# A change to a kernel

A Trainium2 kernel in Tile. Each change is traced through the code before it is run; then its result is given, and at the end why.

## The inputs

From the reference program:

~~~python
D_MODEL = 1024
BATCH = 1
SEQ = 512
DEPTH = 2
N_MIXERS = 3
MEM_LEN = 256
DA_HEADS = 8
DA_HEAD_DIM = 64
DA_QBLOCK = 128
ROPE_THETA = 10000.0
POOL_WINDOWS = (2, 4, 8, 16)
POOL_GROUPS = len(POOL_WINDOWS)
POOL_GROUP_DIM = D_MODEL // POOL_GROUPS
RET_HEADS = 4
RET_QK_DIM = D_MODEL // RET_HEADS
RET_V_DIM = 2 * RET_QK_DIM
RET_CHUNK = 128
XA_HEADS = 4
XA_HEAD_DIM = D_MODEL // XA_HEADS
D_FF = 2816
DEEPNORM_ALPHA = (2 * DEPTH) ** 0.25
DEEPNORM_BETA = (8 * DEPTH) ** -0.25
LN_EPS = 1e-5
N_DA = len(range(0, DEPTH, N_MIXERS))
N_POOL = len(range(1, DEPTH, N_MIXERS))
N_RET = len(range(2, DEPTH, N_MIXERS))
kernel_name = "hybrid_diffattn_pool_retention_deepnorm"
_drawn_inputs = setup_inputs
def setup_inputs(seed: int = 0) -> dict:
    key = jax.random.key(seed)
    ks = jax.random.split(key, 24)
    f32 = jnp.float32
    D, F = D_MODEL, D_FF
    nrm = lambda k, shape, std: jax.random.normal(k, shape, f32) * std
    x = nrm(ks[0], (BATCH, SEQ, D), 1.0)
    mem = nrm(ks[1], (BATCH, MEM_LEN, D), 1.0)
    offset = jax.random.randint(ks[2], (BATCH, 1), 0, 4096, dtype=jnp.int32)
    positions = (jnp.arange(SEQ, dtype=jnp.int32)[None, :] + offset).astype(jnp.int32)
    ffn_w_in = nrm(ks[3], (DEPTH, 2, D, 2 * F), D ** -0.5)
    ffn_w_out = nrm(ks[4], (DEPTH, 2, F, D), F ** -0.5 * DEEPNORM_BETA)
    ln_g = 1.0 + nrm(ks[5], (DEPTH, 4, D), 0.02)
    ln_b = nrm(ks[6], (DEPTH, 4, D), 0.02)
    da_w_qkv = nrm(ks[7], (N_DA, D, 3 * DA_HEADS * 2 * DA_HEAD_DIM), D ** -0.5)
    da_w_o = nrm(ks[8], (N_DA, DA_HEADS * 2 * DA_HEAD_DIM, D),
                 (DA_HEADS * 2 * DA_HEAD_DIM) ** -0.5 * DEEPNORM_BETA)
    da_lam_q = nrm(ks[9], (N_DA, 2, DA_HEAD_DIM), 0.1)
    da_lam_k = nrm(ks[10], (N_DA, 2, DA_HEAD_DIM), 0.1)
    da_subln_g = 1.0 + nrm(ks[11], (N_DA, 2 * DA_HEAD_DIM), 0.02)
    pool_w = nrm(ks[12], (N_POOL, POOL_GROUPS, POOL_GROUP_DIM, POOL_GROUP_DIM),
                 POOL_GROUP_DIM ** -0.5 * DEEPNORM_BETA)
    pool_b = nrm(ks[13], (N_POOL, POOL_GROUPS, POOL_GROUP_DIM), 0.02)
    pool_scale = 1.0 + nrm(ks[14], (N_POOL, D), 0.02)
    ret_w_qkvg = nrm(ks[15], (N_RET, D, 2 * RET_HEADS * RET_QK_DIM + 2 * RET_HEADS * RET_V_DIM),
                     D ** -0.5)
    ret_w_o = nrm(ks[16], (N_RET, RET_HEADS * RET_V_DIM, D),
                  (RET_HEADS * RET_V_DIM) ** -0.5 * DEEPNORM_BETA)
    xa_wq = nrm(ks[17], (DEPTH, D, D), D ** -0.5)
    xa_wkv = nrm(ks[18], (DEPTH, D, 2 * D), D ** -0.5)
    xa_wo = nrm(ks[19], (DEPTH, D, D), D ** -0.5 * DEEPNORM_BETA)
    return {"x": x, "mem": mem, "positions": positions,
            "ffn_w_in": ffn_w_in, "ffn_w_out": ffn_w_out, "ln_g": ln_g, "ln_b": ln_b,
            "da_w_qkv": da_w_qkv, "da_w_o": da_w_o, "da_lam_q": da_lam_q,
            "da_lam_k": da_lam_k, "da_subln_g": da_subln_g,
            "pool_w": pool_w, "pool_b": pool_b, "pool_scale": pool_scale,
            "ret_w_qkvg": ret_w_qkvg, "ret_w_o": ret_w_o,
            "xa_wq": xa_wq, "xa_wkv": xa_wkv, "xa_wo": xa_wo}
def setup_inputs(seed=0):
    import zlib
    import numpy as np
    out = dict(_drawn_inputs(seed))
    spreads = {}
    factors = {'da_lam_q': 8.0, 'da_subln_g': 23.537, 'pool_b': 4.029, 'pool_scale': 25.197}
    for name, (base, spread) in spreads.items():
        noise = np.random.default_rng([zlib.crc32(name.encode()), seed]).standard_normal(out[name].shape)
        drawn = base * np.exp(spread * noise) if base else spread * noise
        out[name] = __import__('jax').numpy.asarray(drawn.astype(out[name].dtype))
    for name, factor in factors.items():
        out[name] = (out[name] * factor).astype(out[name].dtype)
    return out
~~~

## The kernel

This version passes the check below. Parts that the changes do not touch are left out, as marked.

~~~python
import math
from contextlib import ExitStack, contextmanager, nullcontext
import numpy as np
import concourse.bass as bass
import concourse.tile as tile
from concourse import mybir
F32 = mybir.dt.float32
F32R = mybir.dt.float32r
I32 = mybir.dt.int32
AF = mybir.ActivationFunctionType
ALU = mybir.AluOpType
AX = mybir.AxisListType
PSUM = bass.MemoryType.PSUM
P = 128
D = 1024
S = 512
NT = S // P
KC = D // P
DFF = 2816
FC = DFF // P
DEPTH = 2
MEM = 256
ALPHA = (2 * DEPTH) ** 0.25
EPS = 1e-5
DA_H = 8
DA_DK = 64
XA_H = 4
WINDOWS = (2, 4, 8, 16)
LAM_INIT = 0.8 - 0.6 * math.exp(-0.3 * 0)
NEG = -float(2.0**100)
BAND = P + 16
V_FIRST, LEAD, GAP = 6, 6000, 900
W_SC, W_T, W_O, W_E = (1.1, 1.4, 1.8, 2.2), (0.5, 0.7, 0.9, 1.1), (0.4, 0.8, 0.6, 1.1), (0.6, 0.8)
LT, LO, LS = 2, 3, 4
HALVES = (slice(0, DA_DK), slice(DA_DK, P))
FFN_TURNS = (((0, 1, 2), ()), ((3, 4), (0, 1)), ((5, 6), (2, 3)), ((7, 8), (4, 5)), ((9, 10), (6, 7)))
FFN_LAST = (8, 9, 10)
GATES = {"xa": (1, 2)}
LAST = ((0, 0), (0, 1), (1, 0), (1, 1), (0, 2), (1, 2), (0, 3), (1, 3))
TURNS = ((1, 2), (0, 3))
APART, ROUND, LINE = 64, 512, 0
INV_FREQ_BITS = (
# ... lines 43 to 47 left out
def _two_pi_pieces():
    two_pi = 2.0 * math.pi
    pieces, rest = [], two_pi
    for bits in (11, 11, 11):
        e = math.floor(math.log2(abs(rest)))
        unit = 2.0 ** (e - bits + 1)
        c = math.floor(rest / unit) * unit
        pieces.append(c)
        rest -= c
    pieces.append(rest)
    return pieces
# ... lines 59 to 74 left out
WAIT = object()
def drain(units):
    for _ in units:
        pass
class Trunk:
    def __init__(self, tc, a, out, upto=8):
        self.tc, self.nc, self.a, self.out, self.upto = tc, tc.nc, a, out, upto
        self.side, self.late, self.gates = [], [], []
    def split(self, hi, lo, src):
        return (
            self.nc.scalar.copy(hi, src),
            self.nc.vector.tensor_sub(lo, src, hi.bitcast(F32)),
        )
    def split_scaled(self, hi, lo, src, scale):
        self.nc.scalar.activation(hi, src, AF.Copy, scale=scale)
        self.nc.vector.scalar_tensor_tensor(
            lo, src, scale, hi.bitcast(F32), ALU.mult, ALU.subtract
        )
    def act(self, tag, shape=(P, S), dtype=F32R):
        return self.phase[tag].tile(list(shape), dtype, tag=tag, name=tag, bufs=self.bufs[tag])
    def pair(self, tag, shape=(P, S)):
        return self.act(tag, shape), self.act(tag, shape)
    def pool(self, name, **k):
        return self.tc.tile_pool(name=name, bufs=1, reuse_waits="tile", **k)
    def pad(self, ctx, nbytes):
        if nbytes:
            pool = ctx.enter_context(self.pool("pad"))
            pool.tile([P, nbytes // 4], F32, tag="pad", name="pad")
    def to_x(self, ctx):
        self.pad(ctx, ROUND - APART)
    def to_w(self, ctx):
        self.pad(ctx, APART)
    @contextmanager
    def phase_pool(self, gain, spare, **bufs):
        self.gain, self.spare, self.bufs, self.phase = gain, spare, bufs, {}
        with ExitStack() as ctx:
            for t in bufs:
                if t == "_x":
                    self.to_x(ctx)
                else:
                    self.phase[t] = ctx.enter_context(self.pool(t))
            yield
    @contextmanager
    def stage_pools(self, w, raw, order):
        with ExitStack() as ctx:
            self.stage = {}
            for n in order:
                if n == order[0]:
                    self.to_w(ctx)
                if n == "mem":
                    self.to_x(ctx)
                self.stage[n] = ctx.enter_context(self.pool(n))
            self.banks = {n: ctx.enter_context(self.pool(n, space=PSUM)) for n in ("px", "py", "yz")}
            self.w_bufs, self.raw_bufs, self.aux_turn = w, raw, 0
            yield
    def raw_tile(self, shape, tag="raw"):
        return self.stage[tag].tile([P] + list(shape), F32, tag=tag, name=tag, bufs=self.raw_bufs[tag])
    def mm(self, name):
        return self.mmp.tile([P, S], F32, tag="mm", name=name)
    def aux(self, name, tag=None):
        if tag is None:
            tag = list(self.banks)[self.aux_turn % 3]
            self.aux_turn += 1
        return self.banks[tag].tile([P, S], F32, tag=tag, name=name, bufs=2)
    def small(self, tag, shape=(P, 2)):
        return self.smallp.tile(list(shape), F32, tag=tag, name=tag)
    def tmp(self, tag, shape=(P, S)):
        return self.act(tag, shape, F32)
    def mm3(self, out, w, x, start, stop, again=False):
        mm = self.nc.tensor.matmul
        mm(out, w[0], x[0], start=start, stop=False, skip_group_check=again)
        mm(out, w[0], x[1], start=False, stop=False, skip_group_check=again)
        self.last_mm = mm(out, w[1], x[0], start=False, stop=stop, skip_group_check=again)
        return 3 * max(107, out.shape[-1] * 0.42)
    def weave(self, main, side, gap, lead=0):
        self.clock, credit, weight = 0, -lead, 1.0
        for ns in main:
            self.clock += ns
            credit += ns
            while credit >= gap * weight:
                credit -= gap * weight
                weight = next(side, WAIT)
                if weight is WAIT:
                    credit, weight = 0, 1.0
                weight = weight or 1.0
        self.clock = float("inf")
        drain(side)
    def raw(self, shape, src):
        t = self.raw_tile(shape)
        self.nc.sync.dma_start(t, src)
        return t
    def raw_cols(self, w, c0, width=256):
        raw = self.raw_tile((8, 256))
        self.nc.sync.dma_start(
            raw[:, :, :width], w[:, c0 : c0 + width].rearrange("(k p) n -> p k n", p=P)
        )
        return raw
    def split_weights(self, hi, lo, src):
        if not self.gates:
            return self.split(hi, lo, src)
        gate = self.gates.pop(0)
        act, dve = self.turned if gate == NT and not self.late else self.ends[min(gate, NT - 1)]
        with self.tc.issue_after(act.ins):
            first = self.nc.scalar.copy(hi, src)
        with self.tc.issue_after(dve.ins):
            return first, self.nc.vector.tensor_sub(lo, src, hi.bitcast(F32))
    def hl(self, shape):
        return (
            self.stage["wh"].tile(shape, F32R, tag="wh", name="wh", bufs=self.w_bufs),
            self.stage["wl"].tile(shape, F32R, tag="wl", name="wl", bufs=self.w_bufs),
        )
    def load(self, shape, src, homes=None):
        t = homes.pop(0) if homes else self.raw_tile(shape)
        self.nc.sync.dma_start(t, src)
        return t
    def load_cols(self, w, c0, homes=None):
        cols = [w[:, c0 + j * P : c0 + (j + 1) * P] for j in range(2)]
        return [self.load([KC, P], c.rearrange("(k p) n -> p k n", p=P), homes) for c in cols]
    def load_wide(self, w, c0, homes=None):
        rows = [w[j * S : (j + 1) * S, c0 : c0 + 256] for j in range(2)]
        return [self.load([4, 256], r.rearrange("(k p) n -> p k n", p=P), homes) for r in rows]
    def halves(self, raw):
        w = self.hl(list(raw.shape))
        self.weight_splits.append(self.split_weights(w[0], w[1], raw))
        return w
    def halves_wide(self, raws):
        ws = [self.halves(raw) for raw in raws]
        return [(w[0][:, i], w[1][:, i]) for w in ws for i in range(4)]
    def cols(self, raw, j):
        w = self.hl([P, 8, P])
        self.split_weights(w[0], w[1], raw[:, :, j * P : (j + 1) * P])
        return w
    def raw_heads(self, w, c0):
        raw = self.raw_tile((2, KC, P))
        for j in range(2):
            c = c0 + j * P
            self.nc.sync.dma_start(raw[:, j], w[:, c : c + P].rearrange("(k p) n -> p k n", p=P))
        return raw
    def cols_rope(self, raw, j):
        nc = self.nc
        w = self.hl([P, 8, P])
        src = raw[:, j].rearrange("p k (m h q e) -> p (k m) q h e", m=2, h=2, q=2)
        hi, lo = (t.rearrange("p k (m q h e) -> p (k m) q h e", m=2, q=2, h=2) for t in w)
        nc.scalar.copy(hi, src)
        for q in range(2):
            nc.vector.tensor_sub(lo[:, :, q], src[:, :, q], hi[:, :, q].bitcast(F32))
        return w
    def wide(self, raw):
        got = []
        for j in range(0, 8, 4):
            t = self.hl([P, 4, 256])
            self.split_weights(t[0], t[1], raw[:, j : j + 4])
            got += [(t[0][:, i], t[1][:, i]) for i in range(4)]
        return got
    def rows(self, w, k0, kn, c0, homes=None):
        got = []
        for k in range(0, kn, 4):
            n = min(4, kn - k)
            r0 = (k0 + k) * P
            src = lambda j, n: w[r0 + j * P : r0 + (j + n) * P, c0 : c0 + S].rearrange(
                "(k p) n -> p k n", p=P
            )
            if self.raw_bufs["raw"] > 2:
                raws = [self.load([2, S], src(j, 2)) for j in range(0, n, 2)]
            else:
                raw = self.raw_tile((4, S))
                self.nc.sync.dma_start(raw[:, :n], src(0, n))
                raws = [raw[:, j : j + 2] for j in range(0, n, 2)]
            if homes:
                got += [home() for home in homes]
                for j, t in enumerate(got):
                    self.split(t[0], t[1], raws[j // 2][:, j % 2])
# ... lines 247 to 250 left out
    def xs(self, k, t0=0, t1=S):
        h, j = divmod(k, 4)
        return self.xh[h][:, j, t0:t1], self.xl[h][:, j, t0:t1]
    def project(self, out, w, parts=((0, S),)):
        for t0, t1 in parts:
            for k in range(KC):
                yield self.mm3(
                    out[:, t0:t1],
                    (w[0][:, k], w[1][:, k]),
                    self.xs(k, t0, t1),
                    start=k == 0,
                    stop=k == KC - 1,
                )
    def load_row(self, tag, row):
        if self.wide_gain:
            got = [self.tmp(tag, (P, D))]
        else:
            got = [self.tmp(tag) for _ in range(2)]
        n = D // len(got)
        for i, t in enumerate(got):
            src = row[None, i * n : (i + 1) * n]
            self.nc.sync.dma_start(t, src.to_broadcast([P, n]))
        return got
    def begin_ln(self, layer, i, scale):
        self.ln_scale, self.wide_gain = scale, self.gain[0] != "pooled"
        self.ln_gb = [
            self.load_row(tag, self.a[n][layer, i]) for tag, n in zip(self.gain, ("ln_g", "ln_b"))
        ]
        self.ends, self.adds, self.starts = [], {}, []
        self.ln_next = ("pool" if layer else "da", "xa", "ffn", "ffn")[i]
        self.next_gates = GATES.get(self.ln_next, ())
        self.ln_sums = [
            self.smallp.tile([P, 2], F32, tag=f"sums{t}", name="sums", bufs=1) for t in range(NT)
        ]
        self.last_ln = layer * 4 + i + 1 == self.upto
        self.make_xt = not self.last_ln and self.ln_next != "pool"
        if self.make_xt:
            self.new_xt()
    def ln_add(self, t, half, scale, ps):
        X = self.X[t][:, half * S : (half + 1) * S]
        self.adds[half, t] = self.nc.vector.scalar_tensor_tensor(
            X, X, scale, ps, ALU.mult, ALU.add, accum_out=self.ln_sums[t][:, half : half + 1]
        )
    def ln_token(self, t):
# ... lines 295 to 298 left out
        nc.vector.tensor_scalar(mean, s[:, 0:1], s[:, 1:2], -1.0 / D, ALU.add, ALU.mult)
        if self.last_ln or not self.wide_gain:
            cols = [slice(half * S, (half + 1) * S) for half in range(2)]
        else:
            cols = [slice(0, D)]
        if self.wide_gain:
            g, b = ([x[0][:, c] for c in cols] for x in (g, b))
        y = [X[:, c] for c in cols]
        if self.last_ln and t == NT - 1:
            y = [self.tmp(self.spare) for _ in range(2)]
# ... lines 309 to 313 left out
        nc.gpsimd.tensor_tensor(rstd, var, self.mhalf[:, 0:1], ALU.pow)
        for i, c in enumerate(cols):
            begin = nc.vector.scalar_tensor_tensor(y[i], X[:, c], mean, g[i], ALU.add, ALU.mult)
        for i, c in enumerate(cols):
            end = nc.vector.scalar_tensor_tensor(X[:, c], y[i], rstd, b[i], ALU.mult, ALU.add)
            if self.last_ln:
# ... lines 320 to 327 left out
    def summed(self, half, t, scale, ps):
        self.ln_add(t, half, scale, ps)
        if self.late and (half, t) in TURNS:
            self.turn_late(len(self.late) - 1)
        if half:
            self.ln_token(t)
    def turn_late(self, wait=0):
        while self.late[wait:]:
            t = self.late.pop(0)
            for half in range(2):
                self.turn(t, half)
    def new_xt(self):
        self.xh = [self.xtp.tile([P, 4, S], F32R, tag="xh", name="xh") for _ in range(2)]
        self.xl = [self.xtp.tile([P, 4, S], F32R, tag="xl", name="xl") for _ in range(2)]
        self.factors = self.factor_views()
    def turn(self, t, half, two_pass=None):
        pt = self.aux("pt", "px" if "ra" in self.stage else None).rearrange("p (c n) -> p c n", c=4)
        c0 = half * S
        with self.behind() if self.last_mm else nullcontext():
            self.transpose4(pt, [self.X[t][:, c0 + j * P : c0 + (j + 1) * P] for j in range(4)])
        o = slice(t * P, (t + 1) * P)
        if self.ln_next == "ffn":
            hi, lo = self.factors[half]
        else:
            hi, lo = self.xh[half], self.xl[half]
        self.turned = self.split(hi[:, :, o], lo[:, :, o], pt)
    def queue_behind(self, ins, first):
        info = mybir.DependencyInfo(mybir.DependencyClass.NoSync, mybir.DependencyReason.DATA)
        self.tc.add_manual_dep(ins.ins, first.ins.name, info, reason="queue_behind")
    def behind(self):
        return self.tc.issue_after(self.last_mm.ins)
    def transpose4(self, pt, blocks):
        for j, b in enumerate(blocks):
            self.nc.tensor.transpose(pt[:, j], b, self.ident)
    def to_tokens(self, parts, w, k0, kn, first, last, scale, homes=(None, None)):
        nc = self.nc
        ws = [None, None]
        for half, t in LAST if last else sorted(LAST):
            c, o = slice(half * S, (half + 1) * S), slice(t * P, (t + 1) * P)
            if t == 0:
                ws[half] = self.rows(w, k0, kn, half * S, homes[half])
            ps = self.mm("ps")
            for k in range(kn):
                h = parts[k]
                yield self.mm3(ps, (h[0][:, o], h[1][:, o]), ws[half][k], k == 0, k == kn - 1)
            if last:
                self.summed(half, t, scale if first else 1.0, ps)
            else:
                X = self.X[t][:, c]
# ... lines 377 to 379 left out
    def ffn(self, layer, j, ln, beside=None):
        w_in, w_out = self.a["ffn_w_in"][layer, j], self.a["ffn_w_out"][layer, j]
        self.seven_of, self.factors = {}, self.factor_tiles()
        def start(turn):
            ups, down = FFN_TURNS[turn]
            early = (2, 1, 1) if turn == 0 else (0, 0)
            got = [self.up(w_in, u, lane, early[lane]) for lane, u in enumerate(ups)]
            if down:
                got.append(self.down(down, w_out, 2.0 * ALPHA if down[0] == 0 else 1.0))
            for n, g in enumerate(got):
                next(g)
                if turn == n == 0 and self.load_rest:
                    self.load_rest.pop()()
            return got
        works = start(0)
# ... lines 395 to 407 left out
        next(second)
        n = len(FFN_TURNS)
        for turn in range(n):
            behind = turn == n - 1
            for step in range(1 if turn == 0 else 0, 9 if behind else 7):
# ... lines 413 to 418 left out
                if beside and step == turn + 2 == 2:
                    beside()
                for w in works[: None if not behind or step > 1 else -1]:
                    next(w, None)
            works = coming
        drain(works[0])
    def factor_views(self):
        views = [t.rearrange("p a (b n) -> p (a b) n", n=2 * P) for t in self.xh + self.xl]
        got = [v[:, i : i + 4] for v in views for i in (0, 4)]
        return list(zip(got[:4], got[4:]))
    def factor_tiles(self):
        new = lambda: [self.act("xe", (P, 4, 2 * P)) for _ in range(3)]
        return self.factor_views() + list(zip(new(), new()))
    def second_factors(self):
        nc, F, H = self.nc, self.factors, 2 * P
        s1, s2, a21, s3 = (self.tmp(f"b{i}", (P, 4, H)) for i in range(1, 5))
        def part(i, x, o=slice(0, H)):
            self.split(F[i][0][:, :, o], F[i][1][:, :, o], x)
        for t in (2, 3):
            o = slice(t % 2 * P, (t % 2 + 1) * P)
            pts = []
            for half in range(2):
                pt = self.aux("pt", (("py", "yz"), ("px", "py"))[t % 2][half])
                pt = pt.rearrange("p (c n) -> p c n", c=4)
                c0 = half * S
                with self.behind():
                    self.transpose4(pt, [self.X[t][:, c0 + j * P : c0 + (j + 1) * P] for j in range(4)])
                pts.append(pt)
            nc.scalar.copy(a21[:, :, o], pts[0])
# ... lines 448 to 451 left out
        raw = [self.tmp("hb", (P, 4, H)) for _ in range(2)]
# ... lines 453 to 464 left out
    def up(self, w, u, lane, early):
        nc, H = self.nc, 2 * P
        def source(row, col):
            c0 = (col - 1) * DFF + u * H
            return w[(row - 1) * S : row * S, c0 : c0 + H].rearrange("(k p) n -> p k n", p=P)
        def load(tag, *block):
            t = self.raw_tile((4, H), tag)
            nc.sync.dma_start(t, source(*block))
            return t
        def more(t, *block):
            nc.gpsimd.dma_start(t, source(*block), accum_op=ALU.add)
        def operand(raw):
            v = self.hl([P, 4, H])
            splits.append(self.split(v[0], v[1], raw))
            return v
        def product(ps, v, a, start=False):
            x = self.factors[a]
            for j in range(2):
                o = slice(j * P, (j + 1) * P)
                for k in range(4):
                    self.mm3(
                        ps[:, j], (v[0][:, k, o], v[1][:, k, o]), (x[0][:, k], x[1][:, k]),
                        start and j == k == 0, j == 1 and k == 3, True,
                    )
# ... lines 489 to 492 left out
        yz = "py" if third else "yz"
        ra = load("ra", 1, 1)
        rc = load("rc", 2, 1)
        yield
        v = operand(ra)
# ... lines 498 to 510 left out
        y = bank(self.aux("y", yz))
        product(y, v2 or operand(rc), 1, True)
        hr = self.tmp("hr", (P, 2, S))
        h1, h2 = hr[:, :, :H], hr[:, :, H:]
# ... lines 515 to 519 left out
        more(ra, 2, 2)
        rd = load("rc", 2, 2)
        p5 = sp()
        nc.scalar.copy(p5, z)
# ... lines 524 to 562 left out
    def down(self, pairs, w, scale):
        nc = self.nc
        r0 = pairs[0] * 2 * P
        rows = w[r0 : r0 + 4 * P].rearrange("(k c p) n -> p c k n", c=2, p=P)
        def load(i, c, half):
            t = self.tmp(f"b{i}", (P, 2, S))
            nc.sync.dma_start(t, rows[:, c - 1, :, (half - 1) * S : half * S])
            return t
        b11, b21, b12, b22 = load(1, 1, 1), load(2, 2, 1), load(3, 1, 2), load(4, 2, 2)
        yield
        hs = [self.seven_of[u] for u in pairs]
        def operand(raw):
            t = self.hl([P, 2, S])
            self.split(t[0], t[1], raw)
            return [(t[0][:, i], t[1][:, i]) for i in range(2)]
        def more(t, x):
            nc.vector.tensor_tensor(t, t, x, ALU.add)
        def product(ps, b, a, ws, start=False):
            o = slice(b * P, (b + 1) * P)
            for k in range(2):
                h, l = hs[k][a]
                self.mm3(ps, (h[:, o], l[:, o]), ws[k], start and k == 0, k == 1, not start)
        started = set()
        def add(ps, t, half):
            X = self.X[t][:, half * S : (half + 1) * S]
            by = 1.0 if (t, half) in started else scale
            started.add((t, half))
            op = ALU.subtract if half else ALU.add
            nc.vector.scalar_tensor_tensor(X, X, by, ps, ALU.mult, op)
        B = range(2)
# ... lines 593 to 636 left out
    def plain_down(self, w, layer, j, ln):
        tiles = [[self.raw_tile((2, S), t) for t in ("ra", "ra", "rc")]]
        tiles.append([self.tmp(t, (P, 2, S)) for t in ("b4", "b3", "b2")])
        for half in range(2):
            for t, u in zip(tiles[half], FFN_LAST):
                src = w[u * 2 * P : (u + 1) * 2 * P, half * S : (half + 1) * S]
                self.nc.sync.dma_start(t, src.rearrange("(c p) n -> p c n", p=P))
        yield
        if (layer, j) == (1, 0):
# ... lines 646 to 674 left out
    def rope_tables(self):
# ... lines 676 to 680 left out
        V = nc.vector
        V.tensor_copy(ang, pi32)
        V.tensor_scalar(ang, ang, self.rope[:, 0:1], None, ALU.mult)
        M = float(1.5 * 2**23)
        def rounded(dst, src, by):
            V.tensor_scalar(dst, src, float(np.float32(by)), M, ALU.mult, ALU.add)
            V.tensor_scalar(dst, dst, M, None, ALU.subtract)
        def less(m, c):
            V.scalar_tensor_tensor(r, m, -c, r, ALU.mult, ALU.add)
# ... lines 690 to 708 left out
    def lam(self):
# ... lines 710 to 715 left out
        d = self.ropep.tile([P, 2], F32, name="lam_d")
        nc.vector.tensor_reduce(d, lq, AX.X, ALU.add)
        nc.scalar.activation(d, d, AF.Exp)
        n = self.ropep.tile([P, 1], F32, name="nlam")
# ... lines 720 to 722 left out
    def da_values(self, h, vs):
        raw = self.raw_cols(self.a["da_w_qkv"][0], 2 * D + h * P)
        ws = self.wide(raw)
        for t in range(0, NT, 2):
            ps = self.mm("v").rearrange("p (t n) -> p t n", t=2)
            for i in range(2):
                o = (t + i) * P
                for k in range(KC):
                    yield self.mm3(ps[:, i], self.xs(k, o, o + P), ws[k], k == 0, k == KC - 1)
            self.turn_late()
            v = self.act("v", (P, 2, 2, 2, P))
# ... lines 734 to 736 left out
    def da_rope(self, ps):
        nc = self.nc
        t1, t2 = self.tmp("rt"), self.tmp("rt")
        nc.vector.stream_shuffle(t2, ps, [(i + 16) % 32 for i in range(32)])
        nc.vector.tensor_tensor(t1, ps, self.ropeC, ALU.mult)
        nc.gpsimd.tensor_tensor(t2, t2, self.ropeS, ALU.mult)
        nc.vector.tensor_tensor(t1, t1, t2, ALU.add)
        return t1
    def da_query(self, ps):
        nc, t = self.nc, self.da_rope(ps)
        got = [self.act("qk") for m in range(2)]
        scale = DA_DK**-0.5
        for m, q in enumerate(got):
            here, there = HALVES[m], HALVES[1 - m]
            nc.scalar.activation(q[here], t[here], AF.Copy, scale=scale)
            nc.vector.scalar_tensor_tensor(
                q[there], t[here], scale, q[here].bitcast(F32), ALU.mult, ALU.subtract
            )
        return got
    def da_key(self, ps):
        nc, t = self.nc, self.da_rope(ps)
        his, los = [self.act("qk") for m in range(2)], self.low_keys[len(self.heads) % 2]
        for m in range(2):
            here, there = HALVES[m], HALVES[1 - m]
            hi, lo = his[m], los[m]
            nc.scalar.copy(hi[here], t[here])
            nc.vector.tensor_sub(lo[here], t[here], hi[here].bitcast(F32))
            nc.scalar.copy(hi[there], hi[here].bitcast(F32))
        return his, los
# ... lines 766 to 787 left out
    def da_turn(self, st, i):
        pt = self.aux("pt").rearrange("p (c n) -> p c n", c=NT)
        p = st.pop(("p", i))
        self.transpose4(pt, [p[:, j * P : (j + 1) * P] for j in range(i + 1)])
        a = self.pair("a", (P, NT, P))
        self.split(a[0][:, : i + 1], a[1][:, : i + 1], pt[:, : i + 1])
        st["a", i] = a
    def da_out(self, st, i):
# ... lines 796 to 798 left out
        if i % 2 == 0:
            st["po"] = self.aux("po").rearrange("p (i s e) -> p i s e", i=2, s=2)
        a, o, po, mm = st.pop(("a", i)), st["o"], st["po"], nc.tensor.matmul
        for j in range(i + 1):
            v = st["v"][j][:, st["h"] % 2]
# ... lines 804 to 823 left out
    def da_scale(self, st):
        o, f = st["o"], st["f"]
        for i in range(NT):
            self.nc.scalar.activation(o[:, i], o[:, i], AF.Copy, scale=f[:, i : i + 1])
    def da_turn_out(self, st):
        pt, o = self.aux("pt"), st.pop("o")
        self.transpose4(pt.rearrange("p (c n) -> p c n", c=NT), [o[:, i] for i in range(NT)])
        hi, lo = self.pair("oT")
        self.split_scaled(hi, lo, pt, self.subg)
        return hi, lo
    def da_main(self):
        w, w_o = self.a["da_w_qkv"][0], self.a["da_w_o"][0]
        for n in range(0, DA_H, 2):
            vs = []
            if n < V_FIRST:
                yield from self.da_values(n, vs)
            rq, rk = self.raw_heads(w, n * P), self.raw_heads(w, D + n * P)
            for h in range(n, n + 2):
                q = self.mm("q")
                yield from self.project(q, self.cols_rope(rq, h % 2))
                q = self.da_query(q)
                k = self.mm("k")
                yield from self.project(k, self.cols_rope(rk, h % 2))
                k = self.da_key(k)
                sm = self.small("sd", (P, NT, 2))
# ... lines 849 to 852 left out
    def da_side(self):
        n = DA_H * NT
        for s in range(n + LS + 2):
            h, i = divmod(s, NT)
            if s < n:
                while h >= len(self.heads) or self.clock < self.heads[h][0] + LEAD:
                    yield WAIT
                self.da_scores(self.heads[h][1], i)
# ... lines 861 to 866 left out
            if 0 <= s - LO < n:
                while len(self.heads[h][1]["v"]) < NT:
                    yield WAIT
                self.da_out(self.heads[h][1], i)
# ... lines 871 to 879 left out
    def diff_attention(self, layer, ln):
        self.nlam = self.lam()
        self.low_keys = [self.pair("low") for i in range(2)]
        for pair in self.low_keys:
            for m, t in enumerate(pair):
                self.nc.gpsimd.memset(t[HALVES[1 - m]].bitcast(F32), 0.0)
        self.heads, self.oT = [], [None] * DA_H
        self.weave(self.da_main(), self.da_side(), GAP)
        self.begin_ln(layer, ln, 1.0)
        home = lambda tag: lambda: self.pair(tag)
        homes = [[home("qk")] * 4, [home("low"), home("low"), home("p"), home("p")]]
        drain(self.to_tokens(self.oT[4:], self.a["da_w_o"][0], 4, 4, False, True, ALPHA, homes))
    def pool_bands(self):
        nc, L = self.nc, self.layerp
        braw = self.tmp("hb", (P, 4, 2, BAND))
        nc.sync.dma_start(braw, self.a["band"])
        self.bandh, self.bandf = (L.tile([P, 4, BAND], F32R, name=n) for n in ("bandh", "bandf"))
        self.bandl = L.tile([P, 4, 16], F32R, name="bandl")
        nc.scalar.copy(self.bandh, braw[:, :, 0])
        nc.scalar.copy(self.bandf, braw[:, :, 1])
        nc.vector.tensor_sub(
            self.bandl, braw[:, :, 1, :16], self.bandf[:, :, :16].bitcast(F32)
        )
    def pool_weights(self):
        nc = self.nc
        w = self.a["pool_w"][0].rearrange("g k n -> (g k) n")
        rows = self.a["pool_b"].rearrange("l g c -> l (g c)")
        sc, self.shift = self.tmp("ps", (P, D)), self.tmp("ps", (P, D))
        nc.sync.dma_start(sc, self.a["pool_scale"].to_broadcast([P, D]))
        nc.sync.dma_start(self.shift, rows.to_broadcast([P, D]))
        nc.gpsimd.tensor_tensor(self.shift, self.shift, sc, ALU.mult)
        nc.gpsimd.tensor_scalar(self.shift, self.shift, 1.0 / ALPHA, None, ALU.mult)
        self.pool_w = self.load_wide(w, 0)
        for half, t in enumerate(self.pool_w):
            for g in range(2):
                r = t[:, 2 * g : 2 * g + 2]
                c0 = half * S + g * 256
                f = sc[:, None, c0 : c0 + 256].to_broadcast([P, 2, 256])
                nc.gpsimd.tensor_tensor(r, r, f, ALU.mult)
    def pool_mixer(self, layer, ln):
        nc = self.nc
        bandh, bandf, bandl = self.bandh, self.bandf, self.bandl
        self.new_xt()
        xs = [[], []]
        for t in range(NT):
            for half in range(2):
                j = 2 * (t % 2) + half
                x = self.xh[t // 2][:, j], self.xl[t // 2][:, j]
                self.split(x[0], x[1], self.X[t][:, half * S : (half + 1) * S])
                xs[half].append(x)
        pooled = []
        mm = nc.tensor.matmul
        yield
        self.pool_weights()
        for t in range(NT):
            nc.gpsimd.tensor_tensor(self.X[t], self.X[t], self.shift, ALU.add)
        for c in range(KC):
            g = c // 2
            half, o = c // 4, slice((c % 4) * P, (c % 4 + 1) * P)
            pp = self.aux("pp")
            with self.behind():
                for t in range(NT):
                    xh, xl = (x[:, o] for x in xs[half][t])
                    n = BAND if t < NT - 1 else P
                    out = pp[:, t * P : t * P + n]
                    m = (bandf if t == 0 else bandh)[:, g, :n]
                    mm(out, xh, m, start=t == 0, stop=False, skip_group_check=True)
                    if t == 0:
                        m0 = bandl[:, g]
                        mm(out[:, :16], xh, m0, start=False, stop=False, skip_group_check=True)
                    mm(out, xl, m, start=False, stop=t == NT - 1, skip_group_check=True)
            q = self.pair("pooled")
            self.split(q[0], q[1], pp)
            pooled.append(q)
            yield
        wg = self.halves_wide(self.pool_w)
        self.begin_ln(layer, ln, 1.0)
        for t in range(NT):
            o = slice(t * P, (t + 1) * P)
            for half in range(2):
                ps = self.aux("ps")
                for j in range(2):
                    g = half * 2 + j
                    for k in range(2):
                        q = pooled[2 * g + k]
                        self.mm3(
                            ps[:, j * 256 : (j + 1) * 256],
                            (q[0][:, o], q[1][:, o]),
                            wg[2 * g + k],
                            k == j == 0,
                            k == 1 and j == 1,
                            True,
                        )
                self.ln_add(t, half, ALPHA, ps)
                yield
            self.turn_late()
            self.ln_token(t)
    def turn_memory(self, tag):
        nc = self.nc
        src = self.a["mem"][0].rearrange("(m p) (h d) -> p m h d", p=P, h=2)
        raw = [[self.tmp(tag) for h in range(2)] for m in range(2)]
        for m in range(2):
            for h in range(2):
                nc.sync.dma_start(raw[m][h], src[:, m, h])
        self.memT = []
        for c in range(0, KC, 2):
            pt = self.aux("pt").rearrange("p (c m n) -> p c m n", c=2, m=2)
            for i in range(2):
                for m in range(2):
                    o = (c + i) % 4 * P
                    self.nc.tensor.transpose(pt[:, i, m], raw[m][c // 4][:, o : o + P], self.ident)
            t = self.mem_tile(c)
            self.split(t[:, 0], t[:, 1], pt.rearrange("p c m n -> p c (m n)"))
        self.stage["mem"].tile([P, (480 - LINE) // 4], F32, name="mempad")
    def mem_tile(self, c):
        t = self.stage["mem"].tile([P, 2, 2, MEM], F32R, name=f"mem{c}")
        self.memT += [(t[:, 0, i], t[:, 1, i]) for i in range(2)]
        self.mem_tiles.append(t)
        return t
    def keep_memory(self):
        self.kept = []
        for i, t in enumerate(self.mem_tiles):
            d = self.dramp.tile([P, 2, 2, MEM], F32, name=f"kept{i}")
            self.nc.sync.dma_start(d, t.bitcast(F32))
            self.kept.append(d)
    def load_memory(self):
        self.memT, self.mem_tiles = [], []
        for i, d in enumerate(self.kept):
            self.nc.gpsimd.dma_start(self.mem_tile(2 * i), d)
    def xa_kv(self, w, h, ahead=None):
        nc = self.nc
        rk, rv = ahead or (self.load_cols(w, h * 256), None)
        ps = self.mm("pk").rearrange("p (c n) -> p c n", c=2)
        for j in range(2):
            wk = self.halves(rk[j])
            for k in range(KC):
                yield self.mm3(
                    ps[:, j], (wk[0][:, k], wk[1][:, k]), self.memT[k], k == 0, k == KC - 1
                )
        kv = lambda: tuple(
            self.kvp.tile([P, 2, MEM], F32R, tag="kv", name="kv", bufs=8) for _ in range(2)
        )
        kt = kv()
        self.turn_late()
        self.split(kt[0], kt[1], ps)
        wv = self.halves_wide(rv or self.load_wide(w, D + h * 256))
        ps = self.mm("pv").rearrange("p (m n) -> p m n", m=2)
        for m in range(2):
            o = slice(m * P, (m + 1) * P)
            for k in range(KC):
                mt = self.memT[k]
                yield self.mm3(ps[:, m], (mt[0][:, o], mt[1][:, o]), wv[k], k == 0, k == KC - 1)
        v = kv()
        self.split(v[0], v[1], ps)
        return kt, v
    def xa_head(self, qs, kt, v):
        nc = self.nc
        pT = [self.pair("pT") for _ in range(2)]
        ps = []
        for tt in range(0, NT, 2):
            sc = self.aux("xs").rearrange("p (t n) -> p t n", t=2)
            for i in range(2):
                o = slice((tt + i) * P, (tt + i + 1) * P)
                for c in range(2):
                    q = qs[c]
                    self.mm3(
                        sc[:, i], (q[0][:, o], q[1][:, o]), (kt[0][:, c], kt[1][:, c]), c == 0, c == 1
                    )
            mx, sm, rc = self.small("mx"), self.small("sm"), self.small("rx")
            nc.vector.tensor_reduce(mx, sc, AX.X, ALU.max, negate=True)
            p = self.tmp("p", (P, 2, MEM))
            for i in range(2):
# ... lines 1052 to 1069 left out
        for c in range(2):
# ... lines 1071 to 1077 left out
            yield
    def early_kv(self, layer, heads, ahead):
        for h in range(heads):
            self.kv.append((yield from self.xa_kv(self.a["xa_wkv"][layer], h, ahead)))
            ahead = None
    def xa_main(self, layer):
        wq, wkv = self.a["xa_wq"][layer], self.a["xa_wkv"][layer]
        early = len(self.kv)
        for h in range(XA_H):
            if h >= len(self.kv):
                self.kv.append((yield from self.xa_kv(wkv, h)))
            kt, v = self.kv[h]
            qs = []
            ws = [self.halves(lo) for lo in self.load_cols(wq, h * 256)]
            ps = [self.mm("xq") for c in range(2)]
            for p in ((0, 2 * P), (2 * P, S)) if self.late else ((0, S),):
                for c in range(2):
                    yield from self.project(ps[c], ws[c], (p,))
                    self.turn_late(1 - c)
            for c in range(2):
                q = self.pair("q")
                self.split_scaled(q[0], q[1], ps[c], (D // XA_H) ** -0.5)
                qs.append(q)
            self.heads.append((self.clock, (qs, kt, v)))
            if 0 < early and h + early < XA_H:
                self.kv.append((yield from self.xa_kv(wkv, h + early)))
        yield from self.to_tokens(self.oT, self.a["xa_wo"][layer], 0, 4, True, False, ALPHA)
    def xa_side(self):
        for h in range(XA_H):
            while h >= len(self.heads) or self.clock < self.heads[h][0] + 3000:
                yield WAIT
            yield from self.xa_head(*self.heads[h][1])
    def cross_attention(self, layer, ln):
        bufs = dict(q=8, oT=10, gb=2)
        if layer == 0:
            self.kv = []
            mem = self.side_pool("mem")
            with self.xa_pools(4, ("wh", "wl", "raw")):
                self.stage["mem"] = mem
                with self.phase_pool(("gb", "gb"), "p", pT=6, p=4, kv=8, _x=0, **bufs):
                    self.kvp = self.phase["kv"]
                    self.mem_tiles = []
                    with self.tc.high_priority():
                        self.turn_memory("p")
                    self.xa(layer, ln)
            self.close_side()
        else:
            with self.later, self.phase_pool(("gb", "gb"), "p", pT=6, p=4, **bufs):
                self.xa(layer, ln)
    def xa(self, layer, ln):
        self.heads, self.oT = [], []
        self.weave(self.xa_main(layer), self.xa_side(), 2500)
        if layer == 0:
            self.keep_memory()
        self.begin_ln(layer, ln, 1.0)
        kv = lambda: tuple(self.kvp.tile([P, S], F32R, tag="kv", name="kv", bufs=8) for _ in range(2))
        homes = [[lambda: self.pair("q")] * 4, [kv] * 4]
        drain(self.to_tokens(self.oT[4:], self.a["xa_wo"][layer], 4, 4, False, True, ALPHA, homes))
    def run(self):
        tc, nc, a = self.tc, self.nc, self.a
        with ExitStack() as ctx:
            pool = lambda name, bufs, **k: ctx.enter_context(tc.tile_pool(name=name, bufs=bufs, **k))
            self.constp = pool("const", 1)
            self.tokp = pool("tok", 1)
# ... lines 1142 to 1147 left out
            c = lambda shape, name, dt=F32: self.constp.tile(shape, dt, name=name)
            self.X = [self.tokp.tile([P, D], F32, name=f"X{t}") for t in range(NT)]
            load_x = lambda t: nc.sync.dma_start(self.X[t], a["x"][0, t * P : (t + 1) * P, :])
            self.ident = c([P, P], "ident")
            nc.sync.dma_start(self.ident, a["ident"])
            load_x(0)
            load_x(1)
            self.load_rest = [lambda: (load_x(2), load_x(3))]
            self.mhalf = c([P, NT], "mhalf")
            nc.gpsimd.memset(self.mhalf, -0.5)
            self.new_xt()
            self.last_mm = self.begins = None
            self.late, self.ln_next = list(range(NT)), "ffn"
            stages = (self.ffn_first, self.mixer, self.cross_attention, self.ffn_second)
            for i in range(self.upto):
                layer, ln = divmod(i, 4)
                stages[ln](layer, ln)
    def side_pool(self, name):
        self.side.append(self.pool(name, side="right"))
        return self.side[-1].__enter__()
    def close_side(self):
        self.side.pop().__exit__(None, None, None)
    def ffn_pools(self):
        return self.stage_pools(4, dict(ra=4, rc=3), ("wh", "wl", "ra", "rc"))
    def da_pools(self):
        return self.stage_pools(5, dict(raw=2), ("wh", "wl", "raw"))
    def xa_pools(self, raw, order):
        return self.stage_pools(5, dict(raw=raw), order)
    def ffn_phase(self, **more):
        bufs = dict(b1=1, b3=1, b2=1, b4=1, _x=0, xe=6, hb=4, sp=4, ha=4, sr=1, hr=3)
        return self.phase_pool(("hr", "sr"), "sp", **bufs, **more)
    def ffn_first(self, layer, ln):
        with self.ffn_pools():
            if layer == 0:
                self.ropep = self.side_pool("rope")
                with self.ffn_phase():
                    self.ffn(layer, 0, ln, self.da_constants)
            else:
                self.layerp = self.side_pool("pool")
                with self.ffn_phase():
                    self.ffn(layer, 0, ln)
    def ffn_second(self, layer, ln):
        with self.ffn_pools(), self.ffn_phase():
            self.ffn(layer, 1, ln)
    def mixer(self, layer, ln):
        if layer == 0:
            bufs = dict(low=4, rt=2, a=4, p=4, o=1, qk=8, _x=0, v=4, oT=11)
            with self.da_pools(), self.phase_pool(("v", "v"), "rt", **bufs):
                self.diff_attention(layer, ln)
            self.close_side()
        else:
            w, before = self.a["xa_wkv"][layer], (self.adds, self.starts)
            self.later = ExitStack()
            self.later.enter_context(self.xa_pools(5, ("wl", "raw", "mem", "wh")))
            self.kvp = self.later.enter_context(self.pool("kv"))
            with self.phase_pool(("pooled", "pooled"), "sq", ps=2, pooled=20, sq=1):
                with self.tc.high_priority():
                    last = self.raw_tile((4, 256))
                    keys = self.load_cols(w, 0, [self.raw_tile((KC, P)) for j in range(2)])
                    self.load_memory()
                    ahead = keys, self.load_wide(w, D, [self.raw_tile((4, 256)), last])
                side = self.pool_mixer(layer, ln)
                next(side)
                self.kv, self.weight_splits = [], []
                self.weave(self.early_kv(layer, 2, ahead), side, 900, 10000)
            self.hold(*before)
            self.close_side()
    def hold(self, adds, starts):
        splits = self.weight_splits
        self.queue_behind(adds[1, 0], splits[1][1])
        self.queue_behind(starts[0][0], splits[1][0])
    def da_constants(self):
        nc, a = self.nc, self.a
        c = lambda shape, name, dt=F32: self.ropep.tile(shape, dt, name=name)
        self.rope = c([P, 2], "rope")
        nc.sync.dma_start(self.rope, a["rope"])
        self.ropeC, self.ropeS = c([P, S], "ropeC"), c([P, S], "ropeS")
        self.rope_tables()
        m = self.tmp("sp", (P, P))
        nc.sync.dma_start(m, a["mask"])
        self.maskr, self.identr = (c([P, P], n, mybir.dt.bfloat16) for n in ("maskr", "identr"))
        nc.vector.tensor_copy(self.maskr, m)
        nc.vector.tensor_copy(self.identr, self.ident)
        self.subg = c([P, 1], "subg")
        nc.sync.dma_start(self.subg, a["da_subln_g"].rearrange("a p -> p a"))
        nc.vector.tensor_scalar(self.subg, self.subg, 1.0 - LAM_INIT, None, ALU.mult)
_INS = [
    "x", "mem", "positions", "ffn_w_in", "ffn_w_out", "ln_g", "ln_b", "da_w_qkv", "da_w_o",
    "da_lam_q", "da_lam_k", "da_subln_g", "pool_w", "pool_b", "pool_scale",
    "xa_wq", "xa_wkv", "xa_wo",
]
def kernel(**inputs):
# ... lines 1240 to 1245 left out
    for name, a in given.items():
        a = np.ascontiguousarray(a)
        arrays[f"in_{name}_dram"] = a
        aps[name] = nc.dram_tensor(
            f"in_{name}_dram", a.shape, mybir.dt.from_np(a.dtype), kind="ExternalInput"
        ).ap()
    out = nc.dram_tensor("out_0_dram", (1, S, D), F32, kind="ExternalOutput").ap()
    with tile.TileContext(nc) as tc:
        Trunk(tc, aps, out[0]).run()
    r = _run(nc, [arrays], core_ids=[0])
    return r.results[0]["out_0_dram"]
~~~

## The check

Each version is built for the chip and then run in the instruction-level simulator with its race detector on. The run must end, and the outputs must be finite and agree with the reference within bounds. A version can fail by a data race, a semaphore race, a deadlock, NaN or inf, wrong values, a read of memory that it has not written, or a refusal by the build. The simulator fills memory that was never written with NaN and refuses most reads of bytes that still belong to an earlier tile. Tile gives a tile its slot at its first write; tiles of one tag take their slots in the order in which the code first writes them, while other ready work may be reordered; a deadlock over slots is found when the kernel is built.

## Change 1, to the kernel above

~~~diff
--- before.py
+++ after.py
@@ -183,16 +183,18 @@
             self.stage["wh"].tile(shape, F32R, tag="wh", name="wh", bufs=self.w_bufs),
             self.stage["wl"].tile(shape, F32R, tag="wl", name="wl", bufs=self.w_bufs),
         )
-    def load(self, shape, src, homes=None):
-        t = homes.pop(0) if homes else self.raw_tile(shape)
+    def load(self, shape, src, tag=None):
+        tag = tag or self.raw_order[self.raw_turn % len(self.raw_order)]
+        self.raw_turn += 1
+        t = self.raw_tile(shape, tag)
         self.nc.sync.dma_start(t, src)
         return t
-    def load_cols(self, w, c0, homes=None):
+    def load_cols(self, w, c0, tag=None):
         cols = [w[:, c0 + j * P : c0 + (j + 1) * P] for j in range(2)]
-        return [self.load([KC, P], c.rearrange("(k p) n -> p k n", p=P), homes) for c in cols]
-    def load_wide(self, w, c0, homes=None):
+        return [self.load([KC, P], c.rearrange("(k p) n -> p k n", p=P), tag) for c in cols]
+    def load_wide(self, w, c0, tag=None):
         rows = [w[j * S : (j + 1) * S, c0 : c0 + 256] for j in range(2)]
-        return [self.load([4, 256], r.rearrange("(k p) n -> p k n", p=P), homes) for r in rows]
+        return [self.load([4, 256], r.rearrange("(k p) n -> p k n", p=P), tag) for r in rows]
     def halves(self, raw):
         w = self.hl(list(raw.shape))
         self.weight_splits.append(self.split_weights(w[0], w[1], raw))
@@ -909,7 +911,7 @@
         nc.sync.dma_start(self.shift, rows.to_broadcast([P, D]))
         nc.gpsimd.tensor_tensor(self.shift, self.shift, sc, ALU.mult)
         nc.gpsimd.tensor_scalar(self.shift, self.shift, 1.0 / ALPHA, None, ALU.mult)
-        self.pool_w = self.load_wide(w, 0)
+        self.pool_w = self.load_wide(w, 0, "rawe")
         for half, t in enumerate(self.pool_w):
             for g in range(2):
                 r = t[:, 2 * g : 2 * g + 2]
@@ -1112,7 +1114,7 @@
         if layer == 0:
             self.kv = []
             mem = self.side_pool("mem")
-            with self.xa_pools(4, ("wh", "wl", "raw")):
+            with self.xa_pools(("wh", "wl", "raw"), raw=4):
                 self.stage["mem"] = mem
                 with self.phase_pool(("gb", "gb"), "p", pT=6, p=4, kv=8, _x=0, **bufs):
                     self.kvp = self.phase["kv"]
@@ -1171,8 +1173,9 @@
         return self.stage_pools(4, dict(ra=4, rc=3), ("wh", "wl", "ra", "rc"))
     def da_pools(self):
         return self.stage_pools(5, dict(raw=2), ("wh", "wl", "raw"))
-    def xa_pools(self, raw, order):
-        return self.stage_pools(5, dict(raw=raw), order)
+    def xa_pools(self, order, **raw):
+        self.raw_order, self.raw_turn = [t for t in raw for i in range(raw[t])], 0
+        return self.stage_pools(5, raw, order)
     def ffn_phase(self, **more):
         bufs = dict(b1=1, b3=1, b2=1, b4=1, _x=0, xe=6, hb=4, sp=4, ha=4, sr=1, hr=3)
         return self.phase_pool(("hr", "sr"), "sp", **bufs, **more)
@@ -1198,14 +1201,13 @@
         else:
             w, before = self.a["xa_wkv"][layer], (self.adds, self.starts)
             self.later = ExitStack()
-            self.later.enter_context(self.xa_pools(5, ("wl", "raw", "mem", "wh")))
+            self.later.enter_context(self.xa_pools(("wl", "raw", "rawe", "mem", "wh"), raw=3, rawe=2))
             self.kvp = self.later.enter_context(self.pool("kv"))
             with self.phase_pool(("pooled", "pooled"), "sq", ps=2, pooled=20, sq=1):
                 with self.tc.high_priority():
-                    last = self.raw_tile((4, 256))
-                    keys = self.load_cols(w, 0, [self.raw_tile((KC, P)) for j in range(2)])
+                    keys = self.load_cols(w, 0, "rawe")
                     self.load_memory()
-                    ahead = keys, self.load_wide(w, D, [self.raw_tile((4, 256)), last])
+                    ahead = keys, self.load_wide(w, D, "rawe")
                 side = self.pool_mixer(layer, ln)
                 next(side)
                 self.kv, self.weight_splits = [], []
~~~

### Trace

1. Hunks, in order.
 - `load`, `load_cols`, `load_wide`: the `homes` list becomes a `tag`. With no tag, `self.raw_order[self.raw_turn % len(self.raw_order)]` picks it, and `self.raw_turn += 1` runs on every call. Touches staging tiles of 4096 bytes per partition.
 - `pool_weights`: `self.load_wide(w, 0, "rawe")`, two tiles of tag `rawe`.
 - `cross_attention`: call form only, `raw=4`.
 - `xa_pools`: builds `raw_order`, resets `raw_turn`, passes the dict `raw` as buffer counts.
 - `mixer`, layer 1: pools `wl, raw, rawe, mem, wh`, with `raw=3, rawe=2` instead of `raw=5`. The four tiles loaded ahead all take `rawe`.

2. Names and space. `stage_pools` enters one pool per name in `order`, so `self.stage["rawe"]` exists, and `self.raw_bufs["rawe"]` is 2. The tiles `[KC, P]`, `[4, 256]` and `[2, S]` each hold 1024 fp32 values, 4096 bytes. Five slots before, 3 + 2 after: no growth. `rows` tests `self.raw_bufs["raw"] > 2`, and 3 > 2 keeps its branch. No staging tile is read before its own DMA.

3. Layer 0. `raw_order` is four times `raw`, so every turn gives `raw` with 4 slots. The old path without homes also gave `raw` with 4. This hunk closes on `raw=4`.

4. Loads ahead in layer 1. `raw_order` = [raw, raw, raw, rawe, rawe] and `raw_turn` starts at 0.
 - `keys = self.load_cols(w, 0, "rawe")`: rawe tiles 1 and 2; turn becomes 2.
 - `load_memory` does not call `load`.
 - `self.load_wide(w, D, "rawe")`: rawe tiles 3 and 4; turn becomes 4.
 With 2 slots, tiles 3 and 4 wait for the release of the keys.
 Question: is that alone a cycle? The keys are read by `wk = self.halves(rk[j])`, whose `wh`/`wl` tiles are written before those of head 0's values. Nothing the key splits need comes from tiles 3 or 4. It costs overlap, not correctness.

5. The interleaving sets which tag later loads get. `self.weave(self.early_kv(layer, 2, ahead), side, 900, 10000)`: credit starts at -10000, and each `mm3` in `xa_kv` has a last dimension of 256, so 3 * 107.52 = 322.56.
 - Head 0: 16 key products and 16 value products, 32 steps, clock 10321.9, credit 321.9. No side call yet.
 - Step 33 begins head 1. `ahead` is None, so `self.load_cols(w, h * 256)` runs untagged: turn 4 gives `rawe` (tile 5), turn 5 gives `raw` (its tile 1). Turn is 6.
 - Step 34: credit 967 >= 900, first side call in the weave. `next(side)` earlier stopped at the first `yield`, so this call runs `pool_weights` and channel 0.

6. `pool_weights`: `self.load_wide(w, 0, "rawe")` makes rawe tiles 6 and 7. Turn is 8. They follow tiles 4 and 5, which head 0's value split and head 1's first key split release; both are ahead in the code. So `pool_w` can be loaded and then holds both `rawe` slots.
 Its last readers are the splits in `wg = self.halves_wide(self.pool_w)`, after all eight pooled channels.

7. Head 1's values. After its 16 key products (step 48, clock 15482.9), step 49 runs `self.halves_wide(rv or self.load_wide(w, D + h * 256))` with `rv` None. Turn 8: 8 % 5 = 3, `rawe`. Turn 9: 9 % 5 = 4, `rawe`. These are rawe tiles 8 and 9. Both slots are held by tiles 6 and 7, so both DMAs need the release of `pool_w`.

8. Has `wg` been traced by then? Side calls fall at credit multiples of 900. At clock 15482.9 the credit earned is 5482.9, so 6 calls have run: channels 0 to 5. Channels 6 and 7 are calls 7 and 8, and `wg` is in call 9, at earned credit 8100, clock about 18100 (step 57). The bare `yield` gives None, which `weight = weight or 1.0` turns into 1. So head 1's value splits are traced before the `wg` splits.

9. Could the scheduler run the `wg` splits first, since other ready work may be reordered? Both go through `halves`, which calls `self.hl`: tags `wh` and `wl`. Tiles of one tag get their first writes in code order.
 - The head 1 value `wh` tiles are first written by `self.nc.scalar.copy(hi, src)` at step 49.
 - The `wg` `wh` tiles are first written by the same line at step 57, so they stand behind.
 Chain: head 1's value copy waits for its DMA into `rawe`; the DMA waits for the release of a `pool_w` tile; that release waits for a `wg` split; that split's `wh` tile must come after head 1's value tiles. The chain closes on itself. Five `wh` buffers do not help, since order holds the later tile back rather than lack of slots. The `wl` tag has the same order.

10. Can the three `raw` slots break it? At this point `raw` holds only head 1's second key, so slots are free there. But the tags of turns 8 and 9 are fixed at trace time to `rawe`; a free `raw` slot cannot serve them.
 Comparison: formerly all these loads shared five `raw` slots. With `pool_w` holding two, three remained for head 1's values, and the earlier tiles were released by splits that precede them. The cycle comes from splitting the slots 3 + 2 while `raw_turn` also counts tagged loads.

11. Remaining places. `hold` uses `weight_splits[1]`, still head 0's second key split. The scaling on gpsimd, `nc.gpsimd.tensor_tensor(r, r, f, ALU.mult)`, works in place in SBUF as before. Unseen lines of `ln_token` and `rows` do not enter the chain, and `weave` shows its arithmetic in print.

12. Weighing. Nothing found points to a race, a stale read or a space refusal. The slot cycle over `rawe` and `wh` depends on trace order and tag order, not on timing, so it is met on every schedule, when slots are assigned in the build. The forecast is a deadlock.

Verdict before the run: it deadlocks (chance of passing: 5 in 100).

### Result

The version deadlocked.

~~~text
DeadlockException: Deadlock detected!
Tile rawe_15864 (needed by I-15865, InstDMACopy from kernel.py::190) is waiting for a slot of tag 'rawe' (without tag= or offset=, a tile's tag is its name) of pool 'rawe' (bufs=2); all of that tag's slots are held by rawe_15718, rawe_15720.
Tile raw_16428 (needed by I-16429, InstDMACopy from kernel.py::190) is waiting for a slot of tag 'raw' (without tag= or offset=, a tile's tag is its name) of pool 'raw' (bufs=3); all of that tag's slots are held by raw_16202, raw_16204, raw_16334.
If the tiles on a line above must be live at the same time, raise bufs= for their tag or give some of them another tag.
  line 1255, in kernel: with tile.TileContext(nc) as tc:
~~~

## Trying a fix

Steps 7 to 9 found it: `rawe_15864` fits head 1's first value tile, while `rawe_15718` and `rawe_15720` fit `pool_w`, filling `bufs=2`. The three held `raw` slots are later backlog. Head 1's loads must avoid `rawe` until the `wg` splits are traced.

~~~diff
--- before.py
+++ after.py
@@ -1212,5 +1212,7 @@
                 next(side)
                 self.kv, self.weight_splits = [], []
+                order, self.raw_order = self.raw_order, ["raw"]
                 self.weave(self.early_kv(layer, 2, ahead), side, 900, 10000)
+                self.raw_order, self.raw_turn = order, 0
             self.hold(*before)
             self.close_side()
~~~

During the weave head 1 makes four `raw` tiles over three slots; the fourth waits only for the first key split, which precedes it. `pool_w` follows head 0's values in `rawe`, and `weave` drains the side before mixed turns resume, so later `rawe` tiles stand behind the `wg` splits. No pool grows. The remaining risk is a second fault in left-out lines or in the new address order that the deadlock hid; it weighs little. Chance of passing: 87 in 100.

The patched version passed the check.

The run confirms that the build finds no slot cycle and the outputs agree; the patched version was not run on a chip. The patch cures the fault. "Head 1's loads must avoid `rawe`" is too broad: its first key took `rawe` harmlessly, and the values were at fault. The change's mixed turns are given up for these four loads. The reset of `raw_turn` changes nothing here: ten calls of `load` have been counted by the end of the weave, and 10 % 5 is 0. The cure is the line that sets `raw_order` to `["raw"]`.

## Why change 1 failed

The rule is that tiles of one tag get their first writes in code order, here for `wh` and `wl`. A split traced early therefore must not wait for a staging slot that only a later split releases. Before the change, these staging loads shared five `raw` slots, so `pool_w` left three beside it for head 1's values.

On a chip. The build stops while the instructions are being ordered, so no program exists and nothing reaches a chip.

The trace in hindsight. The forecast was right. Step 9 decided it, on the turns of step 7 and the trace order of step 8, and these three hold. The last sentence of step 10 blames more than is needed: had `raw_turn` counted untagged loads only, head 1's values would have come at turns 2 and 3, `raw` and `rawe`, and the second would still have waited for `pool_w`. The passing run bears out step 4: in the patched version the loads ahead still take four `rawe` tiles over two slots. The cycle rests on no left-out line. The trace did not forecast the three held `raw` tiles; they are likely later loads.

To carry over. When staging tiles are divided among tags by a turn counter, list the tag of every load in trace order. Check that no load waits for a tile whose last reader must write an operand tile after that load's reader writes one of the same tag.
